# A change to a kernel

A Trainium2 kernel in Tile for eight cores. Each change is traced through the code before it is run; then its result is given, and at the end why.

## The inputs

From the reference program:

~~~python
D_MODEL = 1024
BATCH = 1
SEQ = 256
DEPTH = 4
CTX_LEN = 256
GRID_W = 64
N_MIXERS = 3
N_HEADS = 16
HEAD_DIM = D_MODEL // N_HEADS
ATTN_SCALE = HEAD_DIM ** -0.5
WIN_ROWS_MAX = 8
WIN_COLS = 16
RPB_ROWS = 2 * WIN_ROWS_MAX - 1
RPB_COLS = 2 * WIN_COLS - 1
CONF_KERNEL = 31
SHORT_KERNEL = 3
D_FF = 4 * D_MODEL
N_MOD = 6
EPS = 1e-6
N_NA = (DEPTH + 2) // 3
N_CONF = (DEPTH + 1) // 3
N_SC = DEPTH // 3
kernel_name = "hybrid_na_conformer_shortconv_dit"
_first_inputs = setup_float32
_narrow_inputs = setup_float32
~~~

The reference program's inputs, by name, type and shape, before any split over the cores:

~~~text
x: bfloat16 [1, 256, 1024]
c: bfloat16 [1, 1024]
ctx: bfloat16 [1, 256, 1024]
c_ctx: bfloat16 [1024]
mod_w: bfloat16 [4, 1024, 6144]
mod_b: bfloat16 [4, 6144]
norm1_g: bfloat16 [4, 1024]
norm2_g: bfloat16 [4, 1024]
mlp_w1: bfloat16 [4, 1024, 4096]
mlp_w2: bfloat16 [4, 4096, 1024]
na_wqkv: bfloat16 [2, 1024, 3072]
na_wo: bfloat16 [2, 1024, 1024]
na_rpb: bfloat16 [2, 16, 15, 31]
cv_w1: bfloat16 [1, 1024, 2048]
cv_b1: bfloat16 [1, 2048]
cv_dw: bfloat16 [1, 31, 1024]
cv_dwb: bfloat16 [1, 1024]
cv_ln_g: bfloat16 [1, 1024]
cv_ln_b: bfloat16 [1, 1024]
cv_w2: bfloat16 [1, 1024, 1024]
cv_b2: bfloat16 [1, 1024]
sc_win: bfloat16 [1, 1024, 3072]
sc_conv: bfloat16 [1, 3, 1024]
sc_wout: bfloat16 [1, 1024, 1024]
final_g: bfloat16 [1024]
~~~

## The kernel

This version passes the check below. Parts that the changes do not touch are left out, as marked.

~~~python
import dataclasses
import ml_dtypes
import numpy as np
import concourse.bass as bass
from concourse import mybir
BF = mybir.dt.bfloat16
F32 = mybir.dt.float32
ALU = mybir.AluOpType
ACT = mybir.ActivationFunctionType
AX = mybir.AxisListType
T = 128
KIND = 256
EPS = 1e-6
FILL = 0.8
NEG = -1e30
LAT, CTX = 0, 1
CORES = ("core_a", "core_b", "hbm")
# ... lines 18 to 26 stand in the diff
        "na_wo": (None, None, ax),
        "na_rpb": (None, ax, None, None),
        "cv_dw": (None, None, ax),
        "cv_dwb": (None, ax),
        "cv_ln_g": (None, ax),
        "cv_ln_b": (None, ax),
        "cv_w2": (None, None, ax),
        "cv_b2": (None, ax),
        "sc_conv": (None, None, ax),
# ... lines 36 to 43 stand in the diff
    for h in range(2):
        for q in range(64):
            flip[h * 64 + 63 - q, h * 64 + q] = 8.0
    mask = np.zeros((128, 64), np.float32)
    for p in range(128):
        qc = 63 - p % 64
        lo = min(max(qc - 8, 0), 48)
        for kc in range(64):
            if not lo <= kc < lo + 16:
                mask[p, kc] = NEG
    return np.concatenate([ident, flip, mask], axis=1).astype(ml_dtypes.bfloat16)
class Wait:
    def __init__(self, us, hot=True):
        self.us, self.hot = us, hot
class On:
    def __init__(self, *aps, hot=True):
        self.aps, self.hot = aps, hot
# ... lines 61 to 64 left out
        self.ready = {}
# ... lines 66 to 95 left out
        self.ready[self.key(dst)] = self.free["dma"] + 0.35
class Engine:
    def __init__(self, eng, name, clock):
        self.eng, self.name, self.clock = eng, name, clock
# ... lines 100 to 110 left out
class Engines:
    def __init__(self, nc, clock):
        self.nc = nc
        for name in ("tensor", "vector", "scalar", "gpsimd"):
            setattr(self, name, Engine(getattr(nc, name), name, clock))
    def __getattr__(self, name):
        return getattr(self.nc, name)
class Kern:
    def __init__(self, tc, ins, outs):
        self.clock = Clock()
        self.tc, self.nc, self.ins, self.out = tc, Engines(tc.nc, self.clock), ins, outs[0]
        self.uid = 0
    def mm(self, shape=(128, 512), dt=F32):
        return self.pmm.tile(list(shape), dt, tag="mm", name="mm")
    def sm(self, shape, dt=F32):
        return self.psm.tile(list(shape), dt, tag="sm", name="sm")
    def wk(self, shape, dt, tag, bufs=2):
        return self.work.tile(list(shape), dt, tag=tag, name=tag, bufs=bufs)
    def next_sem(self):
# ... lines 130 to 143 stand in the diff
    def paced(self, inst, depth):
        q = self.loads
        if depth and len(q) >= depth:
            self.tc.add_manual_dep(
                inst.ins, q[-depth].ins.name,
                mybir.DependencyInfo(mybir.DependencyClass.Sync, mybir.DependencyReason.DATA),
                reason="load pacing")
        q.append(inst)
    def load_weights(self):
        nc, ins, W = self.nc, self.ins, self.wpool
        pid = self.pid_s
        own = bass.ds(pid * 128, 128)
        self.loads, depth = [], 0
        def ld(out, in_):
            self.paced(nc.sync.dma_start(out=out, in_=in_), depth)
        def mod(l):
            n, first = (4, 2048) if l == 0 else (6, 0)
            t = self.mpool.tile([128, 8, 768], BF, tag="modw", name="modw")
            for a in range(0, n, 2):
                cols = bass.ds(pid * (128 * n) + (first + a * 128), 256)
                for b in range(2):
                    ld(
                        out=t[:, 4 * b:4 * b + 4, a * 128:(a + 2) * 128],
                        in_=ins["mod_w"][l, b * 512:(b + 1) * 512, cols].rearrange("(k p) c -> p k c", p=128))
            self.modw[l] = t
        def strided(src, nb, name):
            t = W.tile([128, 8, nb, 128], BF, name=name, tag="win", bufs=3)
            for k in range(8):
                ld(
                    out=t[:, k], in_=src[k * 128:(k + 1) * 128, :].rearrange("p (j c) -> p j c", j=nb)[:, :, own])
            return t
        def plain(src, kt, n, name, parts=2):
            t = W.tile([128, kt, n], BF, name=name, tag=name[:2], bufs=4 if n == 128 else 3)
            s = src.rearrange("(k p) c -> p k c", p=128)
            st = kt // parts
            for a in range(parts):
                ld(out=t[:, a * st:(a + 1) * st], in_=s[:, a * st:(a + 1) * st])
            return t
        def mlp(l):
            self.w1[l] = plain(ins["mlp_w1"][l], 8, 512, f"w1_{l}", 4)
# ... lines 184 to 199 stand in the diff
        depth = 2
        self.load_late()
        mod(1)
        self.cvw1 = strided(ins["cv_w1"][0], 2, "cvw1")
        self.cvw2 = plain(ins["cv_w2"][0], 8, 128, "wo_cv")
        mlp(1)
# ... lines 206 to 211 left out
        self.wqkv[1] = strided(ins["na_wqkv"][1], 3, "wqkv1")
        self.wo[1] = plain(ins["na_wo"][1], 8, 128, "wo1")
        mlp(3)
    def load_small(self):
        nc, ins, C = self.nc, self.ins, self.cpool
        cf = C.tile([128, 320], BF, name="constb")
# ... lines 218 to 240 stand in the diff
        for h in range(2):
            base = ins["na_rpb"][sl, h]
            ap = dataclasses.replace(base, offset=base.offset + 4 * 31 + 15 - 63, ap=[[1, 64], [31, 7], [1, 64]])
            nc.sync.dma_start(out=b[h * 64:(h + 1) * 64], in_=ap)
        self.bias[sl] = b
    def load_late(self):
        nc, ins, C = self.nc, self.ins, self.cpool
        rows = C.tile([N_ROWS - N_EARLY, 128], BF, name="rows1")
        def put(r, n, src):
            nc.sync.dma_start(out=rows[r - N_EARLY:r - N_EARLY + n, :], in_=src)
        pid = self.pid_s
        put(R_FG, 1, ins["final_g"][:].rearrange("(r c) -> r c", r=1))
        put(R_DWB, 1, ins["cv_dwb"][:, :])
        put(R_LNG, 1, ins["cv_ln_g"][:, :])
        put(R_LNB, 1, ins["cv_ln_b"][:, :])
        put(R_B2, 1, ins["cv_b2"][:, :])
# ... lines 257 to 268 stand in the diff
        self.onesb = C.tile([128, 1], BF, name="onesb")
        nc.vector.memset(self.onesb[:], 1.0)
        self.onesf = C.tile([128, 1], F32, name="onesf")
        nc.vector.memset(self.onesf[:], 1.0)
        self.eps = C.tile([128, 1], F32, name="eps")
        nc.vector.memset(self.eps[:], EPS)
        self.avg8 = C.tile([8, 128], F32, name="avg8")
        nc.vector.memset(self.avg8[:], 1.0 / 1024.0)
        self.avg8b = C.tile([8, 128], BF, name="avg8b")
        nc.vector.memset(self.avg8b[:], 1.0 / 1024.0)
        self.pc = C.tile([128, N_ROWS], F32, name="pc")
        ps = self.sm([128, 16], BF)
        nc.tensor.transpose(ps[:], self.cond[:], self.identb[0:16, 0:16])
        craw = self.pc[:, R_C:R_C + 16]
        nc.vector.tensor_copy(craw, ps[:])
        th = C.tile([128, 16], F32, name="cth")
        nc.vector.tensor_scalar(th[:], craw, -80.0, None, ALU.max)
        nc.scalar.activation(th[:], th[:], ACT.Exp, scale=-1.0)
        nc.vector.tensor_scalar(th[:], th[:], 1.0, None, ALU.add)
        nc.vector.reciprocal(th[:], th[:])
        nc.vector.tensor_tensor(th[:], craw, th[:], ALU.mult)
# ... lines 290 to 327 stand in the diff
    def late_params(self):
        nc = self.nc
        n = N_ROWS - N_EARLY
        ps = self.sm([128, n], BF)
        nc.tensor.transpose(ps[:], self.rows1[:], self.identb[0:n, 0:n])
        nc.vector.tensor_copy(self.pc[:, N_EARLY:N_ROWS], ps[:])
    def late_consts(self):
        nc, C = self.nc, self.cpool
        self.diag = C.tile([128, 31, 128], BF, name="diag")
        self.diag3 = C.tile([128, 3, 128], BF, name="diag3")
        yield 0.2
        for j in range(34):
            d, r = (self.diag[:, j], R_DW + j) if j < 31 else (self.diag3[:, j - 31], R_SC + j - 31)
            if j % 2:
                nc.scalar.activation(d, self.identb, ACT.Copy, scale=self.pc[:, r:r + 1])
                yield Wait(0.3, hot=False)
            else:
# ... lines 345 to 353 stand in the diff
                nc.tensor.matmul(ps[:, m, :], w[:, k, m * 128:(m + 1) * 128], cs[:, :, k],
                                 start=k == 0, stop=k == 7)
        snd = C.tile([128, n, 2], F32, name=f"modsnd{l}")
        for s in (LAT, CTX):
            nc.vector.tensor_tensor(snd[:, :, s], ps[:, :, s], self.pc[:, col:col + n], ALU.add)
            nc.vector.tensor_tensor(snd[:, :, s], ps[:, :, 2 + s], snd[:, :, s], ALU.add)
# ... lines 360 to 369 stand in the diff
        self.gs[l], self.own[l] = gs, own
    def rsqrt(self, out, in_):
        nc = self.nc
        n = in_.shape[-1]
        lg = self.wk([128, T + 2], F32, "f", 8)
        nc.scalar.activation(lg[:, 0:n], in_, ACT.Ln, bias=self.eps[:])
        nc.scalar.activation(out, lg[:, 0:n], ACT.Exp, scale=-0.5)
    def square(self, s):
        sq = self.wk([128, T], BF, f"sq{s}")
        self.nc.scalar.activation(sq[:], self.x[s][:], ACT.Square)
        return sq
    def send_scaled(self, s, scale, shift):
        nc = self.nc
        pl = self.wk([128, T + 2], BF, f"pl{s}")
# ... lines 384 to 395 stand in the diff
        row = self.wk([1, 2, T], BF, f"rowb{s}", 1)
        nc.scalar.copy(row[:, 0], ps[:])
        if parts == 2:
# ... lines 399 to 430 stand in the diff
        self.rsqrt(self.R[s][:, 0:T], pr[:])
    def mms(self, lhs, rhs, n, ps=None, stop=True, cols=T):
        start = ps is None
        if start:
            ps = self.mm()
        for k in range(n):
            self.nc.tensor.matmul(ps[:, 0:cols], lhs(k), rhs(k), start=start and k == 0, stop=stop and k == n - 1)
        return ps
    def proj(self, ev, lhs, stop=True):
        return self.mms(lhs, lambda k: ev[:, k, 0:T + 1], 8, None, stop, T + 1)
    def scaled(self, ps, s):
        t = self.wk([128, T + 2], F32, "f", 8)
        self.nc.vector.tensor_tensor(t[:, 0:T + 1], ps[:, 0:T + 1], self.R[s][:, 0:T + 1], ALU.mult)
        return t
    def proj2(self, ev, lhs):
        ps = self.mm((128, 2, 256))
# ... lines 447 to 450 left out
    def scaled2(self, ps, s):
        t = self.wk([128, 2, T + 2], F32, "f2", 5)
        self.nc.vector.tensor_tensor(
            t[:, :, 0:T + 1], ps[:, :, 0:T + 1], self.R[s][:, None, 0:T + 1].to_broadcast([128, 2, T + 1]), ALU.mult)
        return t
    def out_proj(self, s, pay, lhs, gate):
        b = self.turn[s] = 1 - self.turn[s]
        ev = self.ev[s][b]
        sent = self.send([(ev, pay[:, 0:T + 2], ("ag", "R p f -> S p R f"))])
        yield On(ev[:])
        self.arrive(sent)
        ps = self.mms(lhs, lambda k: ev[:, k, 0:T], 8, None, True, T)
        self.add_res(s, ps[:, 0:T], gate)
        yield 0.55
    def add_res(self, s, ps, gate):
        x = self.wk([128, T], F32, f"x{s}", 3)
        self.nc.vector.scalar_tensor_tensor(x[:], ps, gate, self.x[s][:], ALU.mult, ALU.add)
        self.x[s] = x
# ... lines 469 to 475 stand in the diff
            return self.proj2(ev, lambda e, k: w1[:, k, (c + e) * 128:(c + e + 1) * 128])
        def relu2(c, ps):
            t = self.scaled2(ps, s)
            for e in range(2):
                nc.vector.tensor_scalar(t[:, e, 0:T], t[:, e, 0:T], t[:, e, T:T + 1], 0.0, ALU.add, ALU.max)
            nc.scalar.activation(h[c // 2][:], t[:, :, 0:T], ACT.Square)
        first = up(0)
        yield 1.1
        self.scale_row(s, sent_row)
        second = up(2)
        relu2(0, first)
        yield 1.2
        relu2(2, second)
        yield On(h[0][:], hot=False)
        part = self.wk([128, 8, T], BF, f"big{s}", 1)
# ... lines 491 to 493 left out
        pa, pb = self.mm([128, 4, T]), self.mm([128, 4, T])
# ... lines 495 to 501 left out
        nc.scalar.copy(part[:, 0:4], pa[:])
        yield 1.0
        for d in range(1, 4):
            down(pb[:, d], 4 + d, range(4))
        nc.vector.tensor_copy(part[:, 4:6], pb[:, 0:2])
        nc.scalar.copy(part[:, 6:8], pb[:, 2:4])
        yield 0.8
        rv = self.rv[s]
        sent = self.send([(rv, part[:], ("a2a", "R p S f -> S p R f"))])
        yield On(rv[:])
        self.arrive(sent)
        ps = self.mms(lambda k: self.identb, lambda k: rv[:, k], 8)
        self.add_res(s, ps[:, 0:T], self.own[l][:, 5, s // 2:s // 2 + 1])
# ... lines 515 to 570 stand in the diff
        nc.vector.tensor_copy(self.V[:, kind, half], ps[:])
        self.done.add((s, "kv", l))
        yield 0.2
    def attend(self, s, sl):
        nc = self.nc
        kind, half = divmod(s, 2)
        while any((g, "kv", 3 * sl) not in self.done for g in range(0 if kind == LAT else 2, 4)):
            yield Wait(0.2)
        if kind == LAT and sl not in self.masked:
            self.masked.add(sl)
            self.mask(sl)
        qrs = 2 * half, 2 * half + 1
        nk = 4 if kind == LAT else 2
        lo = 0 if kind == LAT else KIND
        n = nk * 128
        nt = T
        PT = self.wk([128, 4, 2, T], BF, f"big{s}", 1)
# ... lines 588 to 590 left out
        def scores(qr):
            S = self.mm()
# ... lines 593 to 604 left out
            P = self.wk([128, 512], BF, "P", 5)
# ... lines 606 to 611 left out
        def flip(qr):
            P, _ = st[qr]
# ... lines 614 to 616 left out
            at = (qr - qrs[0]) * 64
            dst = PT[:, 0:nk, :, at:at + 64]
# ... lines 619 to 633 left out
        for h in range(2):
            p = slice(h * 64, h * 64 + 64)
            o = self.mm()
            for c in range(nk):
                ss, cc = (LAT, c) if kind == LAT and c < 2 else (CTX, c % 2)
                nc.tensor.matmul(o[p, 0:nt], self.V[:, ss, cc, h * 64:(h + 1) * 64], PT[:, c, h, 0:nt],
                                 start=c == 0, stop=c == nk - 1)
            if h:
                nc.scalar.copy(pay[p, 0:nt], o[p, 0:nt])
# ... lines 643 to 646 left out
    def sigmoid(self, z):
        nc = self.nc
        t = self.wk([128, T], F32, "f", 8)
        nc.vector.scalar_tensor_tensor(t[:], z[:], -1.0, z[:], ALU.mult, ALU.min)
        nc.scalar.activation(t[:], t[:], ACT.Exp)
        nc.scalar.activation(t[:], t[:], ACT.Ln, bias=1.0)
        yield On(t[:])
        nc.vector.scalar_tensor_tensor(t[:], z[:], 0.0, t[:], ALU.min, ALU.subtract)
        nc.scalar.activation(t[:], t[:], ACT.Exp)
        return t
# ... lines 657 to 663 stand in the diff
        own = self.own[l]
        both = self.proj2(ev, lambda e, k: w[:, k, 1 - e, :])
        yield 1.1
        self.scale_row(s, sent_row)
        yield On(self.R[s][:])
        t2 = self.scaled2(both, s)
        tg, ta = t2[:, 0], t2[:, 1]
        bb = self.wk([128, 2], F32, f"bb{s}", 1)
        nc.vector.tensor_scalar(bb[:, 1:2], tg[:, T:T + 1], self.pc[:, R_B1 + 1:R_B1 + 2], None, ALU.add)
        th = self.wk([128, T], F32, "f", 8)
        nc.vector.tensor_scalar(th[:], tg[:, 0:T], bb[:, 1:2], None, ALU.add)
        th = yield from self.sigmoid(th)
        yield On(th[:])
        nc.vector.tensor_scalar(bb[:, 0:1], ta[:, T:T + 1], self.pc[:, R_B1:R_B1 + 1], None, ALU.add)
        kind, half = divmod(s, 2)
# ... lines 679 to 689 left out
        ps = self.mm()
# ... lines 691 to 702 left out
        row = self.wk([1, 2, T], F32, f"row{s}", 1)
        nc.scalar.copy(row[:], pst[:])
        sa = self.srow[s]
        sent = self.send([(sa, row[:].rearrange("p a t -> p (a t)"), ("ag", "R p f -> S (R p) f"))])
# ... lines 707 to 715 left out
        nc.vector.tensor_tensor(d[:], us[:, 0], pm[:, 0], ALU.subtract)
        var = self.wk([128, T], F32, "f", 8)
        nc.vector.tensor_tensor(var[:], pm[:, 1], m2[:], ALU.subtract)
        nc.vector.tensor_scalar(var[:], var[:], 0.0, None, ALU.max)
        self.rsqrt(var[:], var[:])
        yield On(var[:])
        nc.vector.tensor_tensor(d[:], d[:], var[:], ALU.mult)
        y = self.wk([128, T], F32, "f", 8)
        nc.vector.tensor_scalar(y[:], d[:], self.pc[:, R_LNG:R_LNG + 1], self.pc[:, R_LNB:R_LNB + 1], ALU.mult, ALU.add)
        th2 = yield from self.sigmoid(y)
        yield On(th2[:])
        pay = self.wk([128, T + 2], BF, f"pl{s}")
        nc.gpsimd.memset(pay[:, T:T + 2], 0.0)
        nc.vector.tensor_tensor(pay[:, 0:T], y[:], th2[:], ALU.mult)
        self.pay[s] = pay
# ... lines 731 to 737 stand in the diff
        self.scale_row(s, sent_row)
        pb = self.proj(ev, lambda k: w[:, k, 0, :])
        yield On(self.R[s][:])
        t2 = self.scaled2(both, s)
        tv, tcg = t2[:, 0], t2[:, 1]
        v = self.wk([128, T], F32, "f", 8)
        nc.scalar.activation(v[:], tv[:, 0:T], ACT.Identity, bias=tv[:, T:T + 1])
        kind, half = divmod(s, 2)
        u = self.cpad[kind]
        nc.vector.scalar_tensor_tensor(
            u[:, 1 + half * T:1 + half * T + T], tcg[:, 0:T], tcg[:, T:T + 1], v[:], ALU.add, ALU.mult)
        tb = self.scaled(pb, s)
        self.done.add((s, "c"))
        yield On(u[:], hot=False)
        while (s ^ 1, "c") not in self.done:
            yield Wait(0.2, hot=False)
        ps = self.mm()
# ... lines 755 to 761 left out
    def final(self, s):
# ... lines 763 to 766 left out
        sq = self.wk([128, 128], BF, f"sq{s}")
        nc.scalar.activation(sq[:], x[:], ACT.Square)
        yield On(sq[:], xf[:])
        px = self.mm([128, 128], BF)
# ... lines 771 to 777 left out
        ev, fsa = self.rv[2 + s], self.fsa[s]
        sent = self.send([(ev, pf[:], ("ag", "R p f -> S p R f")), (fsa, fs[:], ("ag", "R p f -> S p R f"))])
        yield On(ev[:], fsa[:])
        self.arrive(sent)
        ss = self.wk([128, 1], F32, "fss", 2)
        nc.vector.tensor_reduce(ss[:], fsa[:].rearrange("p r t -> p t r"), AX.X, ALU.add)
        lg = self.wk([128, 1], F32, "fsl", 2)
# ... lines 785 to 787 left out
        nc.vector.tensor_scalar(o[:, 0:6], ev[:, 0:6], ss[:], None, ALU.mult)
        nc.scalar.activation(o[:, 6:8], ev[:, 6:8], ACT.Copy, scale=ss[:])
        nc.sync.dma_start(out=self.out[0, s * 128:(s + 1) * 128, :], in_=o[:].rearrange("p r c -> p (r c)"))
        yield 0.1
    def run(self):
        tc, nc = self.tc, self.nc
        from contextlib import ExitStack
        with ExitStack() as st:
            self.cpool = C = st.enter_context(tc.sbuf_pool(name="consts", bufs=1))
            self.wpool = st.enter_context(tc.sbuf_pool(name="weights", bufs=1))
            self.mpool = st.enter_context(tc.sbuf_pool(name="modw", bufs=2))
            self.work = st.enter_context(tc.sbuf_pool(name="work", bufs=2))
            self.pmm = st.enter_context(tc.psum_pool(name="pmm", bufs=5))
            self.pjunk = st.enter_context(tc.psum_pool(name="pjunk", bufs=1))
            self.psm = st.enter_context(tc.psum_pool(name="psm", bufs=2))
# ... lines 803 to 809 stand in the diff
            self.rv = [C.tile([128, 8, T], BF, name=f"rv{g}") for g in range(4)]
# ... lines 811 to 818 stand in the diff
            self.kTf = C.tile([128, 2, KIND], F32, name="kTf")
            self.kT = C.tile([128, 2, KIND], BF, name="kT")
            self.V = C.tile([128, 2, 2, 128], BF, name="V")
            self.upad = [C.tile([128, KIND + 30], BF, name=f"upad{s}") for s in range(2)]
            self.cpad = [C.tile([128, KIND + 2], BF, name=f"cpad{s}") for s in range(2)]
            self.pid_v = nc.vector.partition_id()
            self.cc = st.enter_context(tc.collective(
                replica_groups=[list(range(8))], shared_outs=[t[:] for t in outs], sems=96))
# ... lines 827 to 830 left out
            for g in range(4):
                nc.gpsimd.memset(self.R[g][:, T:T + 2], 1.0)
            for s in range(2):
                nc.gpsimd.memset((self.qbd, self.qbdf)[s][:], 0.0)
                nc.gpsimd.memset(self.upad[s][:], 0.0)
                nc.gpsimd.memset(self.cpad[s][:], 0.0)
            self.prepare()
            self.drive()
    def stream(self, s):
        kind = s // 2
        for l in range(4):
            last = l == 3
# ... lines 843 to 849 stand in the diff
                w = self.wo[sl]
            else:
                yield from (self.conformer if l == 1 else self.shortconv)(s, l)
                w = self.cvw2 if l == 1 else self.scwo
            self.at[s] = l, 1
            yield from self.out_proj(s, self.pay[s], lambda k: w[:, k, :], self.own[l][:, 2, kind:kind + 1])
            self.at[s] = l, 2
            yield from self.mlp(s, l)
        yield from self.final(s)
    def upkeep(self):
        while (2, "kv", 0) not in self.done:
            yield Wait(0.5)
        yield from self.mod(0)
        for l in range(3):
            while max(self.at.values()) < (l, 2):
                yield Wait(0.5)
            if l == 0:
                self.late_params()
            yield from self.mod(l + 1)
            if l == 0:
# ... lines 870 to 877 stand in the diff
        while self.debt >= 0.17:
            self.debt -= 0.17
# ... lines 880 to 886 stand in the diff
        clock = self.clock
        def ready(g):
            w = wants[g]
            return since[g] + w.us if isinstance(w, Wait) else clock.when(w.aps) + 0.05
        while gens:
            now = clock.free["tensor"]
            can = [g for g in gens if ready(g) <= now]
            if not can:
                then = min(ready(g) for g in gens)
                self.idle(then - now)
                clock.free["tensor"] = then
                continue
            g = min(can, key=lambda g: (not wants[g].hot, self.rank(g), ready(g)))
            try:
                got = next(gens[g])
# ... lines 902 to 910 left out
~~~

## The check

Each version is built for the chip and then run in the instruction-level simulator with its race detector on. The run must end, and the outputs must be finite and agree with the reference within bounds. A version can fail by a data race, a semaphore race, a deadlock, NaN or inf, wrong values, a read of memory that it has not written, or a refusal by the build. The simulator fills memory that was never written with NaN and refuses most reads of bytes that still belong to an earlier tile. Tile gives a tile its slot at its first write; tiles of one tag take their slots in the order in which the code first writes them, while other ready work may be reordered; a deadlock over slots is found when the kernel is built.

## Change 1, to the kernel above

~~~diff
--- before.py
+++ after.py
@@ -18,9 +18,6 @@
 def input_shard_spec():
     ax = CORES
     return {
-        "x": (None, None, ax),
-        "ctx": (None, None, ax),
-        "norm1_g": (None, ax),
         "norm2_g": (None, ax),
         "mlp_w1": (None, None, ax),
         "mlp_w2": (None, ax, None),
@@ -36,8 +33,8 @@
         "sc_wout": (None, None, ax),
         "final_g": (ax,),
     }
-R_C, R_CC, R_OWN0, R_MODB0, R_N1, R_N2, N_EARLY = 0, 8, 16, 18, 22, 26, 30
-R_FG, R_DWB, R_LNG, R_LNB, R_B2, R_B1, R_DW, R_SC, R_MODB, N_ROWS = 30, 31, 32, 33, 34, 35, 37, 68, 71, 89
+R_C, R_CC, R_MODB0, R_N1F, R_N2, N_EARLY = 0, 8, 16, 22, 30, 34
+R_FG, R_DWB, R_LNG, R_LNB, R_B2, R_B1, R_DW, R_SC, R_N1, R_MODB, N_ROWS = 34, 35, 36, 37, 38, 39, 41, 72, 75, 79, 97
 def _consts():
     ident = np.eye(128, dtype=np.float32)
     flip = np.zeros((128, 128), np.float32)
@@ -130,14 +127,14 @@
         s = self.cc.sems[self.uid]
         self.uid += 1
         return s
-    def send(self, pairs, behind=None):
-        sem, total, before = behind or (self.next_sem(), 0, [])
+    def send(self, pairs):
+        sem, total = self.next_sem(), 0
         pairs = [(d if isinstance(d, bass.AP) else d[:], src, pat) for d, src, pat in pairs]
         for dst, src, pat in pairs:
             self.clock.transfer(dst, src)
             kw = {"rearrange": pat[1]} if pat[0] == "a2a" else {"repeat": pat[1]}
             total += self.cc.remote_dma_broadcast_einops(dst, src, remote_sem=sem, **kw)
-        return sem, total, before + [d for d, _, _ in pairs]
+        return sem, total, [d for d, _, _ in pairs]
     def arrive(self, sent):
         sem, total, dsts = sent
         self.cc.wait_inc(sem, total, acquire=dsts, expected_ns=2500)
@@ -184,16 +181,25 @@
             self.w2[l] = plain(ins["mlp_w2"][l], 4, 1024, f"w2_{l}", 4)
         self.modw, self.w1, self.w2, self.wqkv, self.wo = {}, {}, {}, {}, {}
         t = self.mpool.tile([128, 8, 768], BF, tag="modw", name="modw")
-        self.modw["own"] = t
-        for k in range(8):
-            ld(out=t[:, k, 0:256].rearrange("p (j c) -> p j c", j=2),
-               in_=ins["mod_w"][0, k * 128:(k + 1) * 128, 0:2048].rearrange("p (j c) -> p j c", j=2)[:, :, own])
+        self.modw["first"] = t
+        for b in range(2):
+            ld(out=t[:, 4 * b:4 * b + 4, 0:256],
+               in_=ins["mod_w"][0, b * 512:(b + 1) * 512, bass.ds(pid * 256, 256)].rearrange("(k p) c -> p k c", p=128))
+        self.xin = W.tile([128, 2, 2, 1024], BF, name="xin", tag="w1", bufs=3)
+        for kind, src in ((CTX, ins["ctx"]), (LAT, ins["x"])):
+            for a in range(2):
+                ld(out=self.xin[:, kind, a], in_=src[0, a * 128:(a + 1) * 128, :])
         depth = 4
         self.wqkv[0] = strided(ins["na_wqkv"][0], 3, "wqkv0")
-        self.clock.ready[t[:].tensor.name] = 6.0
-        self.clock.ready[self.wqkv[0][:].tensor.name] = 12.0
+        self.clock.ready[t[:].tensor.name] = 4.2
+        self.clock.ready[self.xin[:].tensor.name] = 6.5
+        self.clock.ready[self.wqkv[0][:].tensor.name] = 10.5
+        self.wide = {k: W.tile([128, 8, 3, 128], BF, name=f"wide{k}", tag="win", bufs=3) for k in (CTX, LAT)}
+        self.xT = W.tile([128, 2, 8, KIND], BF, name="xT", tag="w2", bufs=3)
+        self.wlow = W.tile([128, 8, 512], BF, name="wlow", tag="w2", bufs=3)
         self.load_rpb(0)
         mod(0)
+        self.clock.ready[self.modw[0][:].tensor.name] = 17.0
         depth = 3
         self.wo[0] = plain(ins["na_wo"][0], 8, 128, "wo0")
         mlp(0)
@@ -218,23 +224,19 @@
         table = nc.inline_tensor(_consts(), "consts")
         cond = C.tile([16, 128], BF, name="cond")
         rows = C.tile([N_EARLY - 16, 128], BF, name="rows")
-        xin = C.tile([128, 2, 2, 128], BF, name="xin")
-        nc.sync.dma_start(out=cf[:], in_=table[:, :])
-        nc.sync.dma_start(out=cond[0:8, :], in_=ins["c"][0].rearrange("(r c) -> r c", c=128))
-        nc.sync.dma_start(out=cond[8:16, :], in_=ins["c_ctx"][:].rearrange("(r c) -> r c", c=128))
         self.pid_s = nc.sync.partition_id()
+        nc.scalar.dma_start(out=cf[:], in_=table[:, :])
+        nc.scalar.dma_start(out=cond[0:8, :], in_=ins["c"][0].rearrange("(r c) -> r c", c=128))
+        nc.scalar.dma_start(out=cond[8:16, :], in_=ins["c_ctx"][:].rearrange("(r c) -> r c", c=128))
         nc.scalar.preload_act_table_set("natural_log_exp_and_others")
-        nc.scalar.dma_start(out=xin[:, CTX], in_=ins["ctx"][0].rearrange("(t p) c -> p t c", p=128))
-        nc.scalar.dma_start(out=xin[:, LAT], in_=ins["x"][0].rearrange("(t p) c -> p t c", p=128))
-        nc.scalar.dma_start(out=rows[R_N1 - 16:R_N1 - 12, :], in_=ins["norm1_g"][:, :])
+        nc.scalar.dma_start(out=rows[R_N1F - 16:R_N1F - 8, :], in_=ins["norm1_g"][0].rearrange("(r c) -> r c", c=128))
         nc.scalar.dma_start(out=rows[R_N2 - 16:R_N2 - 12, :], in_=ins["norm2_g"][:, :])
         pid = nc.gpsimd.partition_id()
         b0 = ins["mod_b"][0]
-        nc.gpsimd.dma_start(out=rows[R_OWN0 - 16:R_OWN0 - 14, :],
-                            in_=b0[0:2048].rearrange("(j c) -> j c", j=2)[:, bass.ds(pid * 128, 128)])
-        nc.gpsimd.dma_start(out=rows[R_MODB0 - 16:R_MODB0 - 12, :],
-                            in_=b0[bass.ds(pid * 512 + 2048, 512)].rearrange("(m c) -> m c", c=128))
-        self.cf, self.cond, self.rows0, self.xin = cf, cond, rows, xin
+        for r, cols in ((0, bass.ds(pid * 256, 256)), (2, bass.ds(pid * 512 + 2048, 512))):
+            src = b0[cols].rearrange("(m c) -> m c", c=128)
+            nc.gpsimd.dma_start(out=rows[R_MODB0 - 16 + r:R_MODB0 - 16 + r + src.shape[0], :], in_=src)
+        self.cf, self.cond, self.rows0 = cf, cond, rows
     def load_rpb(self, sl):
         nc, ins = self.nc, self.ins
         b = self.cpool.tile([128, 7, 64], BF, name=f"rpb{sl}")
@@ -257,12 +259,13 @@
         put(R_B1, 2, ins["cv_b1"][0].rearrange("(j c) -> j c", j=2)[:, bass.ds(pid * 128, 128)])
         put(R_DW, 31, ins["cv_dw"][0])
         put(R_SC, 3, ins["sc_conv"][0])
+        put(R_N1, 4, ins["norm1_g"][:, bass.ds(pid * 128, 128)])
         for l in range(1, 4):
             put(R_MODB + 6 * l - 6, 6, ins["mod_b"][l, bass.ds(pid * 768, 768)].rearrange("(m c) -> m c", c=128))
         self.rows1 = rows
     def prepare(self):
         nc, C = self.nc, self.cpool
-        cf, rows, xin = self.cf, self.rows0, self.xin
+        cf, rows, xin = self.cf, self.rows0, self.xin[:].rearrange("p s t (k c) -> p s t k c", k=8)
         self.identb = cf[:, 0:128]
         self.flip = cf[:, 128:256]
         self.maskf = cf[:, 256:320]
@@ -290,38 +293,137 @@
         self.cs = C.tile([128, 2, 16], BF, name="cs")
         nc.vector.tensor_copy(self.cs[:, 0], th[:])
         nc.vector.tensor_tensor(self.cs[:, 1], th[:], self.cs[:, 0], ALU.subtract)
-        self.x, sq = {}, {}
-        for kind in (CTX, LAT):
-            px = self.sm([128, 2, 128], BF)
-            for t in range(2):
-                nc.tensor.transpose(px[:, t], xin[:, kind, t, :], self.identb)
-            for t in range(2):
-                g = 2 * kind + t
-                self.x[g] = self.wk([128, T], F32, f"x{g}", 3)
-                nc.vector.tensor_copy(self.x[g][:], px[:, t])
-                sq[g] = self.square(g)
         ps = self.sm([128, N_EARLY - 16], BF)
         nc.tensor.transpose(ps[:], rows[:], self.identb[0:N_EARLY - 16, 0:N_EARLY - 16])
         nc.vector.tensor_copy(self.pc[:, 16:N_EARLY], ps[:])
-        sent_row = {g: self.send_row(g, sq[g], 2) for g in (2, 3, 0, 1)}
-        w = self.modw["own"]
+        w = self.modw["first"]
         cs = self.cs[:].rearrange("p e (s k) -> p (e s) k", s=2)
         ps = self.sm([128, 2, 4])
+        snd = C.tile([128, 2, 2], F32, name="modfirst")
         for m in range(2):
             for k in range(8):
                 nc.tensor.matmul(ps[:, m, :], w[:, k, m * 128:(m + 1) * 128], cs[:, :, k], start=k == 0, stop=k == 7)
-        own = self.own0 = C.tile([128, 6, 2], F32, name="modown0")
-        gs = C.tile([128, 2, 2], F32, name="gs0")
-        for m in (1, 0):
-            nc.vector.tensor_scalar(own[:, m, :], ps[:, m, 0:2], self.pc[:, R_OWN0 + m:R_OWN0 + m + 1], None, ALU.add)
-            nc.vector.tensor_tensor(own[:, m, :], ps[:, m, 2:4], own[:, m, :], ALU.add)
-        nc.vector.tensor_scalar(gs[:, 0, :], own[:, 1, :], 1.0, self.pc[:, R_N1:R_N1 + 1], ALU.add, ALU.mult)
-        self.gs[0] = gs
-        hi, sent = {}, {}
-        for g in (2, 3, 0, 1):
-            hi[g], sent[g] = self.send_scaled(g, gs[:, 0, g // 2:g // 2 + 1], own[:, 0, g // 2:g // 2 + 1])
-        for g in (2, 3, 0, 1):
-            self.first[g] = sent[g], (2, sent_row[g]), self.send_low(g, gs[:, 0, g // 2:g // 2 + 1], hi[g])
+        for m in range(2):
+            nc.vector.tensor_scalar(snd[:, m], ps[:, m, 0:2], self.pc[:, R_MODB0 + m:R_MODB0 + m + 1], None, ALU.add)
+            nc.vector.tensor_tensor(snd[:, m], ps[:, m, 2:4], snd[:, m], ALU.add)
+        sent = self.send([(self.modfirst, snd[:].rearrange("p m s -> p (m s)"), ("ag", "R p f -> S p R f"))])
+        self.x = {}
+        ss = C.tile([128, 4], F32, name="ss")
+        rb = C.tile([128, 2, 4], BF, name="rb")
+        lg = C.tile([128, 4], F32, name="ssl")
+        self.R0 = {}
+        for kind in (CTX, LAT):
+            c = slice(2 * kind, 2 * kind + 2)
+            for t in range(2):
+                g = 2 * kind + t
+                px = self.mm([128, 8, 128], BF)
+                for k in range(8):
+                    nc.tensor.transpose(px[:, k], xin[:, kind, t, k], self.identb)
+                dst = self.xT[:, kind, :, t * T:(t + 1) * T]
+                if t:
+                    nc.scalar.copy(dst, px[:])
+                else:
+                    nc.vector.tensor_copy(dst, px[:])
+                sq = self.wk([128, 8, T], BF, f"big{g}", 1)
+                nc.scalar.activation(sq[:], xin[:, kind, t], ACT.Square, accum_out=ss[:, g:g + 1])
+            nc.scalar.activation(lg[:, c], ss[:, c], ACT.Ln, scale=1.0 / 1024.0, bias=self.eps[:])
+            nc.scalar.activation(ss[:, c], lg[:, c], ACT.Exp, scale=-0.5)
+            nc.vector.tensor_copy(rb[:, 0, c], ss[:, c])
+            nc.vector.tensor_tensor(rb[:, 1, c], ss[:, c], rb[:, 0, c], ALU.subtract)
+            pr = self.sm([128, 2, T])
+            for t in range(2):
+                for e in range(2):
+                    nc.tensor.matmul(pr[:, t], rb[:, e, 2 * kind + t:2 * kind + t + 1].to_broadcast([128, 128]),
+                                     self.identb, start=e == 0, stop=e == 1)
+            R = self.R0[kind] = self.wk([128, 2, T + 2], F32, "f2", 5)
+            nc.scalar.copy(R[:, :, 0:T], pr[:])
+        self.arrive(sent)
+        v = self.modfirst[:].rearrange("p r (m s) -> p (r m) s", s=2)
+        self.gsall = C.tile([128, 8, 2], F32, name="gsall")
+        self.shall = C.tile([128, 8, 2], BF, name="shall")
+        nc.vector.scalar_tensor_tensor(self.gsall[:], v[:, 8:16], 1.0,
+                                       self.pc[:, R_N1F:R_N1F + 8, None].to_broadcast([128, 8, 2]), ALU.add, ALU.mult)
+        nc.scalar.copy(self.shall[:], v[:, 0:8])
+    def first_qkv(self, kind):
+        nc = self.nc
+        w, wide, low = self.wqkv[0], self.wide[kind], self.wlow
+        loq = kind == LAT
+        xt = self.xT[:, kind]
+        j0, lows = (0, {0: 0, 1: 1}) if loq else (1, {1: 2})
+        def scale(k):
+            g = self.gsall[:, k, kind:kind + 1]
+            if loq:
+                nc.scalar.activation(wide[:, k], w[:, k], ACT.Copy, scale=g)
+            else:
+                nc.vector.tensor_scalar(wide[:, k], w[:, k], g, None, ALU.mult)
+        def cut(k):
+            g = self.gsall[:, k, kind:kind + 1]
+            a = min(lows.values())
+            dst = low[:, k, a * 128:(a + len(lows)) * 128].rearrange("p (j c) -> p j c", c=128)
+            src = slice(j0, j0 + len(lows))
+            nc.vector.scalar_tensor_tensor(dst, w[:, k, src], g, wide[:, k, src], ALU.mult, ALU.subtract)
+        if not loq:
+            for k in range(8):
+                scale(k)
+                cut(k)
+        else:
+            for k in range(8):
+                scale(k)
+                yield Wait(0.35)
+            for k in range(8):
+                cut(k)
+                yield Wait(0.3)
+        yield On(wide[:], low[:], xt)
+        if not loq:
+            pb = self.sm([128, 3, 2])
+            for j in range(3):
+                for k in range(8):
+                    nc.tensor.matmul(pb[:, j], w[:, k, j], self.shall[:, k], start=k == 0, stop=k == 7)
+            self.bias0 = self.cpool.tile([128, 3, 2], F32, name="bias0")
+            nc.scalar.copy(self.bias0[:], pb[:])
+        order = (1, 2, 0)
+        ps = {}
+        for j in order:
+            ps[j] = self.mm()
+            n = 16 if j in lows else 8
+            for k in range(n):
+                lhs = wide[:, k, j] if k < 8 else low[:, k - 8, lows[j] * 128:lows[j] * 128 + 128]
+                nc.tensor.matmul(ps[j][:, 0:KIND], lhs, xt[:, k % 8], start=k == 0, stop=k == n - 1)
+            yield 0.0
+            t = self.wk([128, 2, T + 2], F32, "f2", 5)
+            nc.vector.tensor_tensor(t[:, :, 0:T], ps[j][:, 0:KIND].rearrange("p (a t) -> p a t", a=2),
+                                    self.R0[kind][:, :, 0:T], ALU.mult)
+            b = self.bias0[:, j, kind:kind + 1]
+            tv = t[:, :, 0:T]
+            if j == 1:
+                nc.scalar.activation(self.kTf[:, kind].rearrange("p (a t) -> p a t", a=2), tv, ACT.Identity, bias=b)
+                if kind == CTX:
+                    nc.vector.tensor_scalar(self.kT[:, kind].rearrange("p (a t) -> p a t", a=2), tv, b, None, ALU.add)
+            elif j == 2:
+                vt = self.wk([128, 2, T], BF, f"vw{kind}", 1)
+                nc.scalar.activation(vt[:], tv, ACT.Identity, bias=b)
+            else:
+                q = self.qbdf if loq else self.qbd
+                for h in range(2):
+                    p = slice(h * 64, h * 64 + 64)
+                    for a in range(2):
+                        src = t[p, a, 0:T].rearrange("p (r c) -> p r c", r=2)
+                        dst = q[p, 2 * a:2 * a + 2, h, :]
+                        if a:
+                            nc.vector.tensor_scalar(dst, src, b[p], None, ALU.add)
+                        else:
+                            nc.scalar.activation(dst, src, ACT.Identity, bias=b[p])
+        yield On(vt[:])
+        for a in range(2):
+            pv = self.sm([128, 128], BF)
+            nc.tensor.transpose(pv[:], vt[:, a], self.identb)
+            nc.vector.tensor_copy(self.V[:, kind, a], pv[:])
+        for a in range(2):
+            g = 2 * kind + a
+            self.x[g] = self.wk([128, T], F32, f"x{g}", 3)
+            nc.vector.tensor_copy(self.x[g][:], self.xT[:, kind, bass.ds(self.pid_v, 1), a * T:(a + 1) * T].rearrange("p k t -> p (k t)"))
+            self.done.add((g, "kv", 0))
+        yield 0.0
     def mask(self, sl):
         b = self.bias[sl][:]
         self.nc.gpsimd.tensor_tensor(b, b, self.maskf[:, None, :].to_broadcast([128, 7, 64]), ALU.add)
@@ -345,9 +447,10 @@
                 nc.vector.tensor_scalar(d, self.identb, self.pc[:, r:r + 1], None, ALU.mult)
     def mod(self, l):
         nc, C = self.nc, self.cpool
-        n, col = (4, R_MODB0) if l == 0 else (6, R_MODB + 6 * l - 6)
+        n, col = (4, R_MODB0 + 2) if l == 0 else (6, R_MODB + 6 * l - 6)
+        w = self.modw[l]
+        yield On(w[:], hot=False)
         ps = self.sm([128, n, 4])
-        w = self.modw[l]
         cs = self.cs[:].rearrange("p e (s k) -> p (e s) k", s=2)
         for m in range(n):
             for k in range(8):
@@ -360,10 +463,10 @@
         sent = self.send([(self.modall[l], snd[:].rearrange("p m s -> p (m s)"), ("ag", "R p f -> S p R f"))])
         yield On(self.modall[l][:])
         self.arrive(sent)
-        own = self.own0 if l == 0 else C.tile([128, 6, 2], F32, name=f"modown{l}")
+        own = C.tile([128, 6, 2], F32, name=f"modown{l}")
         v = self.modall[l][:].rearrange("p r (m s) -> p (r m) s", s=2).rearrange("p (j b) s -> p b j s", b=8)
         nc.vector.tensor_copy(own[:, 6 - n:6], v[:, bass.ds(self.pid_v, 1)].rearrange("p b j s -> p (b j) s"))
-        gs = self.gs[0] if l == 0 else C.tile([128, 2, 2], F32, name=f"gs{l}")
+        gs = C.tile([128, 2, 2], F32, name=f"gs{l}")
         for e, (row, j) in enumerate(((R_N1, 1), (R_N2, 4))):
             if l or e:
                 nc.vector.tensor_scalar(gs[:, e, :], own[:, j, :], 1.0, self.pc[:, row + l:row + l + 1], ALU.add, ALU.mult)
@@ -384,12 +487,8 @@
         nc.vector.tensor_scalar(pl[:, 0:T], self.x[s][:], scale, None, ALU.mult)
         nc.vector.tensor_copy(pl[:, T:T + 2], shift.to_broadcast([128, 2]))
         b = self.turn[s] = 1 - self.turn[s]
-        return pl, self.send([(self.ev[s][b], pl[:, 0:T + 2], ("ag", "R p f -> S p R f"))])
-    def send_low(self, s, scale, hi):
-        lo = self.wk([128, T], BF, f"lo{s}", 1)
-        self.nc.vector.scalar_tensor_tensor(lo[:], self.x[s][:], scale, hi[:, 0:T], ALU.mult, ALU.subtract)
-        return self.send([(self.rv[s], lo[:], ("ag", "R p f -> S p R f"))])
-    def send_row(self, s, sq, parts, behind=None):
+        return self.send([(self.ev[s][b], pl[:, 0:T + 2], ("ag", "R p f -> S p R f"))])
+    def send_row(self, s, sq, parts):
         nc = self.nc
         ps = self.sm([1, T])
         nc.tensor.matmul(ps[:], self.onesb[:], sq[:], start=True, stop=True)
@@ -399,32 +498,24 @@
             nc.vector.tensor_tensor(row[:, 1], ps[:], row[:, 0], ALU.subtract)
         return self.send([(
             self.rows[s][:].rearrange("p a t -> p (a t)")[:, 0:parts * T],
-            row[:, 0:parts].rearrange("p a t -> p (a t)"), ("ag", "R p f -> S (R p) f"))], behind)
+            row[:, 0:parts].rearrange("p a t -> p (a t)"), ("ag", "R p f -> S (R p) f"))])
     def send_norm(self, s, l, n):
-        m, lo = s // 2, None
-        if l == 0 and n == 0:
-            sent, row, lo = self.first[s]
-        else:
-            while l not in self.own:
-                yield Wait(0.3)
-            _, sent = self.send_scaled(s, self.gs[l][:, n, m:m + 1], self.own[l][:, 3 * n, m:m + 1])
-            sq = self.square(s)
-            yield On(sq[:])
-            parts = 2 if l % 3 == 0 and n == 0 else 1
-            joint = n == 0 and (l == 3 or l == 2 and m == CTX)
-            row = self.send_row(s, sq, parts, sent if joint else None)
-            if joint:
-                sent, row = row, None
-            row = parts, row
+        m = s // 2
+        while l not in self.own:
+            yield Wait(0.3)
+        sent = self.send_scaled(s, self.gs[l][:, n, m:m + 1], self.own[l][:, 3 * n, m:m + 1])
+        sq = self.square(s)
+        yield On(sq[:])
+        parts = 2 if l == 3 and n == 0 else 1
+        row = self.send_row(s, sq, parts)
         ev = self.ev[s][self.turn[s]]
-        yield On(ev[:], *([self.wqkv[0][:]] if lo else []), hot=False)
+        yield On(ev[:], hot=False)
         self.arrive(sent)
-        self.got[s] = ev, row, lo
+        self.got[s] = ev, (parts, row)
     def scale_row(self, s, sent_row):
         nc = self.nc
         parts, sent_row = sent_row
-        if sent_row is not None:
-            self.arrive(sent_row)
+        self.arrive(sent_row)
         pr = self.sm([128, T])
         for e in range(parts):
             nc.tensor.matmul(pr[:], self.avg8b[:], self.rows[s][:].rearrange("p a t -> p (a t)")[:, e * T:(e + 1) * T], start=e == 0, stop=e == parts - 1)
@@ -469,7 +560,7 @@
     def mlp(self, s, l):
         nc = self.nc
         yield from self.send_norm(s, l, 1)
-        ev, sent_row, _ = self.got[s]
+        ev, sent_row = self.got[s]
         w1, w2 = self.w1[l], self.w2[l]
         h = [self.wk([128, 2, T], BF, f"h{e}{s}", 1) for e in range(2)]
         def up(c):
@@ -515,56 +606,32 @@
         yield 0.55
     def qkv(self, s, l, sl, want_q):
         nc = self.nc
-        precise = l == 0
         yield from self.send_norm(s, l, 0)
-        ev, sent_row, sent_lo = self.got[s]
+        ev, sent_row = self.got[s]
         w = self.wqkv[sl]
         kind, half = divmod(s, 2)
-        loq = precise and kind == LAT
         mine = slice(half * T, half * T + T)
-        def block(j, stop):
-            return self.proj(ev, lambda k: w[:, k, j, :], stop)
-        def low(j, ps):
-            self.mms(lambda k: w[:, k, j, :], lambda k: self.rv[s][:, k], 8, ps)
-        def put_k(ps):
-            t = self.scaled(ps, s)
-            b = t[:, T:T + 1]
-            if precise:
-                nc.scalar.activation(self.kTf[:, kind, mine], t[:, 0:T], ACT.Identity, bias=b)
-            if kind == CTX or not precise:
-                nc.vector.tensor_scalar(self.kT[:, kind, mine], t[:, 0:T], b, None, ALU.add)
-        def put_q(ps):
-            t = self.scaled(ps, s)
-            q = self.qbdf if loq else self.qbd
-            for h in range(2):
-                p = slice(h * 64, h * 64 + 64)
-                nc.scalar.activation(q[p, 2 * half:2 * half + 2, h, :], t[p, 0:T].rearrange("p (a c) -> p a c", a=2),
-                                     ACT.Identity, bias=t[p, T:T + 1])
-        pk = block(1, not precise)
+        def block(j):
+            return self.proj(ev, lambda k: w[:, k, j, :])
+        pk = block(1)
         yield 0.55
         self.scale_row(s, sent_row)
-        pv = block(2, True)
+        pv = block(2)
         yield 0.8
-        if not precise:
-            put_k(pk)
+        t = self.scaled(pk, s)
+        nc.vector.tensor_scalar(self.kT[:, kind, mine], t[:, 0:T], t[:, T:T + 1], None, ALU.add)
         t = self.scaled(pv, s)
         v = self.wk([128, T], BF, f"vT{s}", 1)
         nc.scalar.activation(v[:], t[:, 0:T], ACT.Identity, bias=t[:, T:T + 1])
         if want_q:
-            pq = block(0, not loq)
+            pq = block(0)
             yield 0.55
-            if not loq:
-                put_q(pq)
-        if precise:
-            yield On(self.rv[s][:], hot=False)
-            self.arrive(sent_lo)
-            low(1, pk)
-            put_k(pk)
-            yield 0.55
-        if loq:
-            low(0, pq)
-            put_q(pq)
-            yield 0.55
+            t = self.scaled(pq, s)
+            for h in range(2):
+                p = slice(h * 64, h * 64 + 64)
+                nc.scalar.activation(
+                    self.qbd[p, 2 * half:2 * half + 2, h, :], t[p, 0:T].rearrange("p (a c) -> p a c", a=2),
+                    ACT.Identity, bias=t[p, T:T + 1])
         yield On(v[:])
         ps = self.sm([128, 128], BF)
         nc.tensor.transpose(ps[:], v[:], self.identb)
@@ -657,7 +724,7 @@
     def conformer(self, s, l):
         nc = self.nc
         yield from self.send_norm(s, l, 0)
-        ev, sent_row, _ = self.got[s]
+        ev, sent_row = self.got[s]
         while not self.taps:
             yield Wait(0.3)
         w = self.cvw1
@@ -731,7 +798,7 @@
     def shortconv(self, s, l):
         nc = self.nc
         yield from self.send_norm(s, l, 0)
-        ev, sent_row, _ = self.got[s]
+        ev, sent_row = self.got[s]
         w = self.scw
         both = self.proj2(ev, lambda e, k: w[:, k, 2 - e, :])
         yield 1.1
@@ -803,7 +870,6 @@
             self.debt = 0.0
             self.junk = self.pjunk.tile([128, 320], F32, name="junk")
             self.done, self.masked = set(), set()
-            self.first = {}
             self.taps, self.bias = False, {}
             self.turn, self.gs, self.own, self.got, self.pay = [0] * 4, {}, {}, {}, {}
             self.ev = [[C.tile([128, 8, T + 2], BF, name=f"ev{g}{i}") for i in range(2)] for g in range(4)]
@@ -811,8 +877,9 @@
             self.rows = [C.tile([8, 2, T], BF, name=f"ra{g}") for g in range(4)]
             self.srow = [C.tile([8, 2 * T], F32, name=f"sra{g}") for g in range(4)]
             self.modall = [C.tile([128, 8, 12 if l else 8], F32, name=f"modall{l}") for l in range(4)]
+            self.modfirst = C.tile([128, 8, 4], F32, name="modfirsts")
             self.fsa = [C.tile([128, 8, 1], F32, name=f"fsa{h}") for h in range(2)]
-            outs = [*sum(self.ev, []), *self.rv, *self.rows, *self.srow, *self.modall, *self.fsa]
+            outs = [*sum(self.ev, []), *self.rv, *self.rows, *self.srow, *self.modall, self.modfirst, *self.fsa]
             self.R = [C.tile([128, T + 2], F32, name=f"R{g}") for g in range(4)]
             self.qbd = C.tile([128, 4, 2, 64], BF, name="qbd")
             self.qbdf = C.tile([128, 4, 2, 64], F32, name="qbdf")
@@ -843,7 +910,8 @@
             self.at[s] = l, 0
             if l % 3 == 0:
                 sl = l // 3
-                yield from self.qkv(s, l, sl, not last or kind == LAT)
+                if last:
+                    yield from self.qkv(s, l, sl, kind == LAT)
                 if last and kind == CTX:
                     return
                 yield from self.attend(s, sl)
@@ -870,8 +938,8 @@
                 yield from self.late_consts()
                 self.taps = True
     def rank(self, g):
-        if g not in self.x:
-            return 99, 0
+        if g not in self.at:
+            return {"first1": (-1, 0), "first0": (0, 4)}.get(g, (99, 0))
         return 3 * self.at[g][0] + self.at[g][1], (g + 2) % 4
     def idle(self, us):
         self.debt += us * FILL
@@ -880,7 +948,8 @@
             self.nc.nc.tensor.matmul(self.junk[:], self.identb, self.cf[:], start=True, stop=True)
     def drive(self):
         self.at = dict.fromkeys(range(4), (0, 0))
-        gens = {g: self.stream(g) for g in (2, 3, 0, 1)}
+        gens = {"first1": self.first_qkv(CTX), "first0": self.first_qkv(LAT)}
+        gens.update((g, self.stream(g)) for g in (2, 3, 0, 1))
         gens["upkeep"] = self.upkeep()
         wants = dict.fromkeys(gens, Wait(0.0))
         since = dict.fromkeys(gens, 0.0)
~~~

### Trace

1. Hunks, in order.
   - The shard spec drops "x", "ctx" and "norm1_g". The row indices are renumbered: N_EARLY is 34 and N_ROWS is 97.
   - `send` loses `behind`.
   - `load_weights`: a first mod_w tile. xin joins tag "w1" and is loaded by DMA. `wide` (two tiles) goes to tag "win", and `xT` and `wlow` go to tag "w2".
   - `load_small`: DMAs move to the scalar queue, and the norm1_g and mod_b rows change.
   - `load_late`: four R_N1 rows.
   - `prepare`: the first modulation is gathered through `modfirst`. Transposes go into `mm` banks, squares into `big{g}`, and R0 into "f2".
   - `first_qkv` is new. It writes wide, wlow, kTf, kT, V, qbd, qbdf, bias0 and x.
   - `mod`, `send_norm` and `qkv` lose l = 0 special cases, and `send_norm` and `scale_row` lose the joint sends.
   - `run`, `stream`, `rank` and `drive`: modfirst becomes a shared out, and two new generators are started.

2. Row indices. Early rows 16 to 33 make 18: mod_b at 16..21 (2 + 4), norm1 of layer 0 at 22..29, norm2 at 30..33. The `rows` tile has N_EARLY - 16 = 18 rows, so it fits. Late rows 34 to 96 make 63: R_N1 at 75..78 and R_MODB at 79..96 (18). The transpose uses identb[0:63, 0:63]. In `mod(0)`, R_MODB0 + 2 = 18 matches the four columns from 2048. The numbers are consistent.

3. The modulation gather. Core r loads columns r*256..r*256+255, which are blocks 2r and 2r+1. After the gather, `(r m)` enumerates blocks 0..15: 0..7 are shift, 8..15 are scale. `v[:, 8:16]` feeds gsall and `v[:, 0:8]` feeds shall. The order is right, and `self.arrive(sent)` stands before the first read of modfirst.

4. Sizes of the shared tags, per partition. xin is 2*2*1024*2 = 8192 B, and w1 is 8*512*2 = 8192 B. xT is 2*8*256*2 = 8192 B and wlow is 8192 B, against w2 at 4*1024*2 = 8192 B. wide is 8*3*128*2 = 6144 B, equal to wqkv0. No slot grows, so space is not the question here. Who gets each slot, and when, is.

5. Tag "w1". xin's first write is `ld(out=self.xin[:, kind, a], ...)`, in `load_weights` ahead of `mlp(0)`. Its order is xin, w1_0, w1_1, ... Its readers are the transposes and Square in `prepare`, which read none of the later w1 tiles. This tag has no cycle of its own.

6. Tag "w2", bufs=3. Does `self.xT = W.tile(...)`, placed ahead of `mlp(0)`, hold a slot from there? A slot is given at the first write, and no line of `load_weights` writes xT or wlow. xT's first write is `nc.vector.tensor_copy(dst, px[:])` in `prepare`. `prepare` reads `self.xin` and `self.modw["first"]`, both set by `load_weights`, so all the DMAs of `load_weights` stand earlier in the code.

7. First writes for "w2", by hand. `mlp(0)` writes w2_0 (slot 0), `mlp(1)` writes w2_1 (slot 1), and printed `mlp(3)` writes w2_3. Lines 206 to 211 are left out; with the three printed calls alone, w2_3 takes slot 2. xT is then the fourth first write and wlow the fifth. A further layer's tile among the unseen lines would only push xT later.

8. What frees a slot for xT? The earliest is w2_0, whose readers are the `down` matmuls of `mlp(s, 0)`. Those need the layer-0 stream: `attend` waits for `(g, "kv", 0)` and reads V, kT and qbd, which `first_qkv` computes from `xt = self.xT[:, kind]`. `self.x[g]` is also copied from xT. So xT waits on w2_0's release, w2_0's release on mlp 0, and mlp 0 on xT. w2_1 and w2_3 are read later still. The cycle closes.

9. Could the scheduler place xT ahead of the w2 DMAs? Tiles of one tag are first written in code order, so it cannot. The `clock.ready` lines are Python bookkeeping for emission order and allocate nothing.

10. Tag "win", bufs=3, has the same shape. DMA first writes are wqkv0, cvw1 and wqkv1 in print (shortconv's weight is presumably among the unseen lines). wide[CTX] is first written by `scale(k)` in `first_qkv`, fourth or later. Slot 0 is held by wqkv0, and `nc.vector.tensor_scalar(wide[:, k], w[:, k], g, ...)` itself reads wqkv0 while it needs the slot. Further readers of wqkv0 are `cut` and the bias matmuls after it. cvw1 and wqkv1 are read only in layers 1 and 3. This is a second, independent cycle, also settled by printed lines.

11. Remaining places. `px = self.mm([128, 8, 128], BF)` is 2048 B, one bank, and transposes do not accumulate. `pr` is [128, 2, 128] fp32 = 1024 B; its two groups (t = 0, 1) run one after the other on disjoint columns. The Trainium skill's PSUM page says a first matmul clears the bank's written bits but not its data, so the finished group t = 0 keeps its sums.

12. "f2", bufs=5: two R0 tiles plus three `t` tiles fill five slots. The next t waits on readers of earlier ones, which need no later f2 tile. `big{g}` with one buffer holds sq, read by nobody after its Square, so it comes free for PT and part.

13. bias0 is made by the CTX generator and read by the LAT one. CTX ranks (-1, 0) against (0, 4), and LAT yields sixteen waits before its `On`, so the attribute exists first. `bass.ds(self.pid_v, 1)` is used on the vector engine, and pid_v is set before `drive`.

14. Semaphores: one new send replaces twelve first-layer sends. The undone joint sends add six (four in layer 3, two in layer 2), so the 96 are not exceeded by this change. Each `arrive` still waits on the full total of its own semaphore.

15. Weighing. Steps 8 and 10 each give a slot cycle on every schedule, found while the kernel is built and before any value is computed. Nothing else traced fails earlier. The forecast is a deadlock: xT and wide are declared early but first written behind weight tiles whose release depends on them.

Verdict before the run: it deadlocks (chance of passing: 5 in 100).

### Result

The version deadlocked.

~~~text
concourse.bass_interp.DeadlockException: Deadlock detected!
Tile modw_262 (needed by I-263, InstDMACopy from kernel.py::155) is waiting for a slot of tag 'modw' (without tag= or offset=, a tile's tag is its name) of pool 'modw' (bufs=2); all of that tag's slots are held by modw_202, modw_233.
If the tiles on a line above must be live at the same time, raise bufs= for their tag or give some of them another tag.
Core 0, ins I-264, InstDMACopy from kernel.py::155 deadlocked waiting for instruction I-263, InstDMACopy from kernel.py::155 to start in instruction I-264
Core 0, ins I-265, InstDMACopy from kernel.py::155 deadlocked waiting for instruction I-263, InstDMACopy from kernel.py::155 to complete in instruction I-265
Core 0, ins I-273, InstDMACopy from kernel.py::155 deadlocked waiting for instruction I-267, InstDMACopy from concourse/kernel
~~~

## Trying a fix

Steps 8 and 10 found this. By creation counts `modw_202`, `modw_233` and `modw_262` are likely `mod(0)`, `mod(1)` and unseen `mod(2)`; `first_qkv`, stuck on "w2" and "win", blocks `mod(0)`'s readers. Early first writes of `wide`, `xT` and `wlow` supply the slots. The message is cut.

~~~diff
--- before.py
+++ after.py
@@ -198,4 +198,8 @@
         self.xT = W.tile([128, 2, 8, KIND], BF, name="xT", tag="w2", bufs=3)
         self.wlow = W.tile([128, 8, 512], BF, name="wlow", tag="w2", bufs=3)
+        for k in (CTX, LAT):
+            nc.gpsimd.memset(self.wide[k][:, 0, 0, 0:1], 0.0)
+        nc.gpsimd.memset(self.xT[:, 0, 0, 0:1], 0.0)
+        nc.gpsimd.memset(self.wlow[:, 0, 0:1], 0.0)
         self.load_rpb(0)
         mod(0)
~~~

The memsets make "win" run wqkv0, both `wide` tiles, then cvw1, and "w2" run xT, wlow, then w2_0. Later weights wait only for `first_qkv`, which needs no later load. Every byte read is rewritten and no space is added. A remaining risk is the five "mm" banks under the new interleaving, which the first deadlock may have hidden. Chance of passing: 77 in 100.

The patched version passed the check.

The patched version builds and passes, so the early first writes suffice; it was not run on a chip. The memsets were tried together, so none is proven alone. The patch cures the fault and keeps the change whole. `mod(2)` stands in left-out lines and was inferred; the counts of printed tiles and loads fit the numbers in the message. "Later weights wait only for `first_qkv`" is too narrow: `mod(2)` would wait for `mod(0)`'s readers, and, if the left-out lines also load layer 2's mlp, `mlp(3)`'s "w2" tile would wait for mlp readers.

## Why change 1 failed

Tile's rule decides the case: a tile gets its slot at its first write, and tiles of one tag are first written in code order. The tag "modw" only shows where the load order stopped: `mod(0)`'s matmuls fill a tile of tag "sm", whose first write comes after that of `pv` in `first_qkv`. `pv` needs `xT` and `wide`, which come after the printed loads of `mlp(3)` and `wqkv[1]` in "w2" and "win", and those loads stand behind the stalled one. Before the change, layer 0 received its activations in `ev` and `rv` from `consts`, so no computed tile needed a slot of a weight tag.

On a chip. The build stops while the instructions are being ordered, so no program exists and nothing reaches a chip.

The trace in hindsight. The forecast of a deadlock was right. Steps 6 to 10 decided it, and their order of first writes holds. The trace did not follow tag "modw", where the build stopped, nor the "sm" tiles that hold back `mod(0)`'s matmuls. Step 7 allowed for left-out loads, and step 10 guessed at shortconv's weight there; neither count changes the cycle. Step 12's claim that the readers of earlier tiles need no later f2 tile holds for the `t` tiles only: `R0` is read by the very writes that fill later f2 tiles. The patched version leaves `R0` in "f2" and passes, so that looseness hid no second fault.

To carry over. When a computed scratch tile joins a tag shared with prefetched weights, list that tag's first writes in code order, not its `tile()` calls, and check that no earlier-listed weight's load needs the scratch tile, nor any release that the scratch tile must wait for to get one of the tag's `bufs` slots, including through another tag that stalls a load which `paced` makes the later loads wait for.
